# A change to a kernel

A Trainium2 kernel in Tile for eight cores. Each change is traced through the code before it is run; then its result is given, and at the end why.

## The inputs

From the reference program:

~~~python
D_MODEL = 1024
BATCH = 1
SEQ = 1024
DEPTH = 2
HEAD_DIM = 64
MIX_WIDTH = 1024
A_HEADS = 4
A_KV_HEADS = 2
B_HEADS = 4
B_QK_DIM = 32
B_V_DIM = 64
C_HEADS = 4
C_Q_LORA = 256
C_KV_LORA = 128
C_NOPE = 64
C_ROPE = 32
C_V_DIM = 64
D_HEADS = 4
DILATED_CONFIGS = ((128, 1), (512, 4), (2048, 16))
D_FF = 2816
GRID_W = 64
Q_BLOCK = 128
ROPE_THETA = 10000.0
NORM_EPS = 1e-6
IN_SPLITS = (
    A_HEADS * HEAD_DIM, A_KV_HEADS * HEAD_DIM, A_KV_HEADS * HEAD_DIM,
    B_HEADS * 2 * B_QK_DIM, B_HEADS * 2 * B_QK_DIM, B_HEADS * B_V_DIM,
    C_Q_LORA, C_KV_LORA, C_ROPE,
    D_HEADS * HEAD_DIM, D_HEADS * HEAD_DIM, D_HEADS * HEAD_DIM,
)
IN_WIDTH = sum(IN_SPLITS)
kernel_name = 'hybrid_parallel_heads_encoder'
_drawn_inputs = setup_float32
def setup_float32(seed: int = 0) -> dict:
    key = jax.random.key(0)
    ks = jax.random.split(key, 26)
    f32 = jnp.float32
    def nrm(k, shape, fan_in):
        return jax.random.normal(k, shape, f32) * fan_in ** -0.5
    def gain(k, n):
        return 1.0 + 0.02 * jax.random.normal(k, (DEPTH, n), f32)
    return {
        'x': jax.random.normal(ks[0], (BATCH, SEQ, D_MODEL), f32),
        'norm1_g': gain(ks[1], D_MODEL),
        'w_in': nrm(ks[2], (DEPTH, D_MODEL, IN_WIDTH), D_MODEL),
        'a_qn_g': gain(ks[3], HEAD_DIM),
        'a_kn_g': gain(ks[4], HEAD_DIM),
        'b_qn_g': gain(ks[5], B_QK_DIM),
        'b_kn_g': gain(ks[6], B_QK_DIM),
        'b_lam_q1': 0.1 * jax.random.normal(ks[7], (DEPTH, B_QK_DIM), f32),
        'b_lam_k1': 0.1 * jax.random.normal(ks[8], (DEPTH, B_QK_DIM), f32),
        'b_lam_q2': 0.1 * jax.random.normal(ks[9], (DEPTH, B_QK_DIM), f32),
        'b_lam_k2': 0.1 * jax.random.normal(ks[10], (DEPTH, B_QK_DIM), f32),
        'b_sub_g': gain(ks[11], B_V_DIM),
        'c_qa_g': gain(ks[12], C_Q_LORA),
        'c_kva_g': gain(ks[13], C_KV_LORA),
        'c_wqb': nrm(ks[14], (DEPTH, C_Q_LORA, C_HEADS * (C_NOPE + C_ROPE)), C_Q_LORA),
        'c_wkvb': nrm(ks[15], (DEPTH, C_KV_LORA, C_HEADS * (C_NOPE + C_V_DIM)), C_KV_LORA),
        'c_qn_g': gain(ks[16], C_NOPE + C_ROPE),
        'c_kn_g': gain(ks[17], C_NOPE + C_ROPE),
        'd_qn_g': gain(ks[18], HEAD_DIM),
        'd_kn_g': gain(ks[19], HEAD_DIM),
        'w_out': nrm(ks[20], (DEPTH, MIX_WIDTH, D_MODEL), MIX_WIDTH),
        'norm2_g': gain(ks[21], D_MODEL),
        'w_up': nrm(ks[22], (DEPTH, D_MODEL, 2 * D_FF), D_MODEL),
        'conv_w': nrm(ks[23], (DEPTH, 3, 2 * D_FF), 3),
        'conv_b': 0.02 * jax.random.normal(ks[24], (DEPTH, 2 * D_FF), f32),
        'w_down': nrm(ks[25], (DEPTH, D_FF, D_MODEL), D_FF),
    }
def setup_float32(seed=0):
    import zlib
    import numpy as np
    out = dict(_drawn_inputs(seed))
    spreads = {}
    factors = {'norm1_g': 2.96,
     'a_qn_g': 8.0,
     'a_kn_g': 8.0,
     'b_qn_g': 5.798,
     'b_kn_g': 5.506,
     'b_lam_k1': 2.882,
     'b_lam_q2': 5.293,
     'b_lam_k2': 8.0,
     'b_sub_g': 4.718,
     'c_qa_g': 8.0,
     'c_kva_g': 8.0,
     'c_qn_g': 8.0,
     'c_kn_g': 8.0,
     'd_qn_g': 8.0,
     'd_kn_g': 8.0,
     'norm2_g': 2.705,
     'conv_b': 2.761}
    for name, (base, spread) in spreads.items():
        noise = np.random.default_rng([zlib.crc32(name.encode()), seed]).standard_normal(out[name].shape)
        drawn = base * np.exp(spread * noise) if base else spread * noise
        out[name] = jnp.asarray(drawn.astype(out[name].dtype))
    for name, factor in factors.items():
        out[name] = (out[name] * factor).astype(out[name].dtype)
    return out
def setup_inputs():
    return {k: jnp.asarray(v).astype(jnp.bfloat16) for k, v in setup_float32(0).items()}
~~~

## The kernel

This version passes the check below.

~~~python
import math
from contextlib import ExitStack
import numpy as np
import concourse.bass as bass
from concourse import mybir
F16 = mybir.dt.float16
F32 = mybir.dt.float32
BF = mybir.dt.bfloat16
AF = mybir.ActivationFunctionType
OP = mybir.AluOpType
AX = mybir.AxisListType
P = 128
EPS = 1e-6
GROUPS = [list(range(8))]
RING = 15
MASKED = 30000.0
def input_shard_spec():
    return {"x": (None, ("core_a", "core_b", "hbm"), None)}
def _tables():
    pos = np.arange(1024, dtype=np.float64)
    freq = 1.0 / (10000.0 ** (np.arange(0, 32, 2, dtype=np.float64) / 32))
    def cs(ang):
        c, s = np.cos(ang), np.sin(ang)
        return np.concatenate([c, c], -1), np.concatenate([-s, s], -1)
    cr, sr = cs((pos // 64)[:, None] * freq)
    cc, sc = cs((pos % 64)[:, None] * freq)
    cm, sm = cs(pos[:, None] * freq)
    rope = np.concatenate([cr, cc, sr, sc, cm, sm], -1).astype(np.float32)
    slopes = 2.0 ** (-8.0 * np.arange(1, 9) / 8)
    d = np.abs(np.arange(1920)[None, :] - 896 - np.arange(128)[:, None])
    cnt = (d <= 64) * 1.0 + ((d <= 256) & (d % 4 == 0)) + (d % 16 == 0)
    lc = np.log(np.maximum(cnt, 1e-30))
    bias = np.zeros((128, 5, 1920), np.float32)
    bias[:, 0] = d
    for h in range(4):
        bias[:, 1 + h] = np.where(cnt > 0, slopes[4 + h] * d - lc, MASKED)
    return rope.reshape(8, 128, 192), bias.astype(np.float16)
def kernel(tc, ins, outs):
    nc = tc.nc
    with (
        tc.sbuf_pool(name="const", bufs=1) as cp,
        tc.sbuf_pool(name="ring", bufs=RING) as ring,
        tc.sbuf_pool(name="work", bufs=1) as wp,
        tc.psum_pool(name="psum", bufs=1) as pp,
    ):
        _body(tc, nc, ins, outs[0], cp, ring, wp, pp)
def _body(tc, nc, ins, out, cp, ring, wp, pp):
    V, S, G, T = nc.vector, nc.scalar, nc.gpsimd, nc.tensor
    pid_s = nc.sync.partition_id()
    pid_v = nc.vector.partition_id()
    rope_np, bias_np = _tables()
    rope_d = nc.inline_tensor(rope_np, name="rope_tab")
    bias_d = nc.inline_tensor(bias_np, name="bias_tab")
    id_d = nc.inline_tensor(np.eye(128, dtype=np.float16), name="ident_tab")
    idb_d = nc.inline_tensor(np.eye(128, dtype=np.float32).astype(mybir.dt.np(BF)), name="identb_tab")
    bigpool = [None]
    def big(name="big"):
        return bigpool[0].tile([P, 1024], F32, name=name, tag="big", bufs=3)
    def small16(name="sm16"):
        return pp.tile([P, 8, 128], F16, name=name, tag="sm", bufs=2)
    def small32(name="sm32"):
        return pp.tile([P, 512], F32, name=name, tag="sm", bufs=2)
    def t4(name="t4"):
        return wp.tile([P, 1024], F32, name=name, tag="t4", bufs=4)
    def t2(name="t2"):
        return wp.tile([P, 1024], F16, name=name, tag="t2", bufs=8)
    def tiny(n, name="tiny"):
        return wp.tile([P, n], F32, name=name, tag="tiny%d" % n, bufs=4)
    x16 = wp.tile([P, 1024], BF, name="x16", tag="t2", bufs=8)
    nc.sync.dma_start(out=x16[:], in_=ins["x"][0])
    ident = cp.tile([P, P], F16, name="ident")
    nc.sync.dma_start(out=ident[:], in_=id_d[:, :])
    def bload(name, n):
        t = cp.tile([P, 2, n], BF, name="g_" + name)
        nc.sync.dma_start(out=t[:], in_=ins[name][:, :].partition_broadcast(P))
        return t
    n1g = [None, None]
    n2g = [None, None]
    def nload(name, l):
        t = wp.tile([P, 1024], BF, name=name, tag="ng", bufs=2)
        nc.sync.dma_start(out=t[:], in_=ins[name][l].partition_broadcast(P))
        return t
    n1g[0] = nload("norm1_g", 0)
    def wload(view, shape):
        t = ring.tile([P, 2048], BF, name="w", tag="w")
        n = int(np.prod(shape))
        v = t[:, 0:n].rearrange("p (a b) -> p a b", a=shape[0])
        nc.sync.dma_start(out=v, in_=view)
        return v
    def wview(name, l, c0, c1, k0, k1):
        return ins[name][l].rearrange("(k p) n -> p k n", p=P)[:, k0:k1, c0:c1]
    xf = cp.tile([P, 1024], F32, name="xf")
    V.tensor_copy(xf[:], x16[:])
    rope = cp.tile([P, 192], F32, name="rope")
    nc.sync.dma_start(out=rope[:], in_=rope_d[bass.ds(pid_s, 1)].rearrange("a p n -> (a p) n"))
    gr = {}
    for nm, n in [("c_qa_g", 256), ("c_kva_g", 128), ("a_qn_g", 64), ("a_kn_g", 64), ("b_qn_g", 32), ("b_kn_g", 32),
                  ("c_qn_g", 96), ("c_kn_g", 96), ("d_qn_g", 64), ("d_kn_g", 64), ("b_sub_g", 64),
                  ("b_lam_q1", 32), ("b_lam_k1", 32), ("b_lam_q2", 32), ("b_lam_k2", 32)]:
        gr[nm] = bload(nm, n)
    biasB = cp.tile([P, 1024], F16, name="biasB")
    biasD = cp.tile([P, 4, 1024], F16, name="biasD")
    identb = cp.tile([P, P], BF, name="identb")
    cwraw = cp.tile([88, 4, 128], BF, name="cwraw")
    def late_loads():
        j0 = (7 - pid_s) * 128
        nc.sync.dma_start(out=biasB[:], in_=bias_d[:, 0, bass.ds(j0, 1024)])
        nc.sync.dma_start(out=biasD[:], in_=bias_d[:, 1:5, bass.ds(j0, 1024)])
        nc.sync.dma_start(out=identb[:], in_=idb_d[:, :])
        for l in range(2):
            nc.sync.dma_start(out=cwraw[44 * l:44 * l + 44, 0:3, :], in_=ins["conv_w"][l].rearrange("t (c p) -> c t p", p=P))
            nc.sync.dma_start(out=cwraw[44 * l:44 * l + 44, 3, :], in_=ins["conv_b"][l].rearrange("(c p) -> c p", p=P))
    eps = cp.tile([P, 1], F32, name="eps")
    V.memset(eps[:], EPS)
    mA = cp.tile([P, 258], F16, name="mA")
    mB = cp.tile([P, 516], F16, name="mB")
    mC = cp.tile([P, 1284], F16, name="mC")
    mD = cp.tile([P, 516], F16, name="mD")
    for m in (mA, mB, mC, mD):
        G.memset(m[:], 1.0)
    eA = cp.tile([P, 8, 258], F16, name="eA")
    eB = cp.tile([P, 8, 516], F16, name="eB")
    eC = cp.tile([P, 8, 772], F16, name="eC")
    eCl = cp.tile([P, 8, 512], F16, name="eCl")
    eD = cp.tile([P, 8, 516], F16, name="eD")
    hmine = cp.tile([P, 8, 2], F16, name="hmine")
    halo = cp.tile([P, 10, 16], F16, name="halo")
    G.memset(halo[:], 0.0)
    tabs = [None, None]
    C_a, S_a, C_m, S_m = rope[:, 0:64], rope[:, 64:128], rope[:, 128:160], rope[:, 160:192]
    def make_tables(l):
        d = {}
        TC = cp.tile([P, 6, 64], F32, name="TC%d" % l)
        TS = cp.tile([P, 6, 64], F32, name="TS%d" % l)
        for h0, h1, g, sc in ((0, 4, gr["a_qn_g"], -0.125), (4, 6, gr["a_kn_g"], 1.0)):
            nh = h1 - h0
            gs = cp.tile([P, 64], F32, name="gsA%d_%d" % (l, h0))
            G.tensor_scalar(gs[:], g[:, l, :], sc, None, OP.mult)
            G.tensor_tensor(TC[:, h0:h1, :], gs[:].unsqueeze(1).to_broadcast([P, nh, 64]),
                            C_a.unsqueeze(1).to_broadcast([P, nh, 64]), OP.mult)
            gsv = gs[:].rearrange("p (a x f) -> p a x f", a=2, x=2)
            sv = S_a.rearrange("p (a x f) -> p a x f", a=2, x=2)
            tv = TS[:].rearrange("p h (a x f) -> p h a x f", a=2, x=2)
            for xx in range(2):
                for aa in range(2):
                    G.tensor_tensor(tv[:, h0:h1, aa, xx, :], sv[:, aa, xx, :].unsqueeze(1).to_broadcast([P, nh, 16]),
                                    gsv[:, aa, 1 - xx, :].unsqueeze(1).to_broadcast([P, nh, 16]), OP.mult)
        d["TC"], d["TS"] = TC, TS
        gB = cp.tile([P, 8, 32], F32, name="gB%d" % l)
        gB0 = cp.tile([P, 32], F32, name="gB0%d" % l)
        G.tensor_tensor(gB0[:], gr["b_qn_g"][:, l, :], gr["b_kn_g"][:, l, :], OP.mult)
        for h in range(4):
            G.tensor_scalar(gB[:, 2 * h:2 * h + 2, :], gB0[:].unsqueeze(1).to_broadcast([P, 2, 32]),
                            -(32 ** -0.5) * 2.0 ** (h + 1), None, OP.mult)
        gD = cp.tile([P, 64], F32, name="gD%d" % l)
        G.tensor_tensor(gD[:], gr["d_qn_g"][:, l, :], gr["d_kn_g"][:, l, :], OP.mult)
        G.tensor_scalar(gD[:], gD[:], -0.125, None, OP.mult)
        gC = cp.tile([P, 96], F32, name="gC%d" % l)
        G.tensor_scalar(gC[:], gr["c_qn_g"][:, l, :], -(96 ** -0.5), None, OP.mult)
        gCk = cp.tile([P, 32], F32, name="gCk%d" % l)
        G.tensor_copy(gCk[:], gr["c_kn_g"][:, l, 64:96])
        for nm, gg in (("q", gC[:, 64:96]), ("k", gCk[:])):
            a = cp.tile([P, 32], F32, name="mC%s%d" % (nm, l))
            b = cp.tile([P, 32], F32, name="mS%s%d" % (nm, l))
            G.tensor_tensor(a[:], gg, C_m, OP.mult)
            G.tensor_tensor(b[:, 0:16], gg[:, 16:32], S_m[:, 0:16], OP.mult)
            G.tensor_tensor(b[:, 16:32], gg[:, 0:16], S_m[:, 16:32], OP.mult)
            d["mC" + nm], d["mS" + nm] = a, b
        gCn = cp.tile([P, 64], F32, name="gCn%d" % l)
        G.tensor_tensor(gCn[:], gC[:, 0:64], gr["c_kn_g"][:, l, 0:64], OP.mult)
        li = 0.8 - 0.6 * math.exp(-0.3 * l)
        gsub = cp.tile([P, 64], F32, name="gsub%d" % l)
        G.tensor_scalar(gsub[:], gr["b_sub_g"][:, l, :], 1.0 - li, None, OP.mult)
        lam2 = cp.tile([P, 2, 32], F32, name="lam2%d" % l)
        G.tensor_tensor(lam2[:, 0, :], gr["b_lam_q1"][:, l, :], gr["b_lam_k1"][:, l, :], OP.mult)
        G.tensor_tensor(lam2[:, 1, :], gr["b_lam_q2"][:, l, :], gr["b_lam_k2"][:, l, :], OP.mult)
        d.update(gB=gB, gD=gD, gCn=gCn, gsub=gsub, lam2=lam2, li=li)
        tabs[l] = d
    def lam_tables(l):
        if True:
            d = tabs[l]
            ls = cp.tile([P, 2], F32, name="ls%d" % l)
            V.reduce_sum(out=ls[:], in_=d["lam2"][:], axis=AX.X)
            S.activation(ls[:], ls[:], AF.Exp)
            lv = cp.tile([P, 2], F32, name="lv%d" % l)
            V.memset(lv[:], 1.0)
            V.scalar_tensor_tensor(lv[:, 1:2], ls[:, 1:2], -d["li"], ls[:, 0:1], OP.add, OP.subtract)
            d["lamv"] = lv
    cw = cp.tile([P, 4, 88], F32, name="cw")
    def conv_tables():
        ps = pp.tile([P, 4, 128], BF, name="cwT", tag="sm", bufs=2)
        for t in range(4):
            T.transpose(ps[:, t, 0:88], cwraw[:, t, :], identb[0:88, 0:88])
        V.tensor_copy(cw[:], ps[:, :, 0:88])
    def rstd_of(ss, n, dim, name):
        r = wp.tile([P, n], F32, name=name, tag="rstd%d" % n, bufs=4)
        S.activation(r[:], ss, AF.Ln, bias=eps[:], scale=1.0 / dim)
        S.activation(r[:], r[:], AF.Exp, scale=-0.5)
        return r
    def row_rstd():
        ss = tiny(2, "ss")
        for hf in range(2):
            sq = t4("sqx")
            S.activation(sq[:, 0:512], xf[:, hf * 512:hf * 512 + 512], AF.Square, accum_out=ss[:, hf:hf + 1])
        s1 = tiny(1, "s1")
        V.tensor_tensor(s1[:], ss[:, 0:1], ss[:, 1:2], OP.add)
        return rstd_of(s1[:], 1, 1024, "rx")
    def transposes(dst_ps, src16, n, width=128):
        for i in range(n):
            T.transpose(dst_ps[0:width, i, :], src16[:, i * width:(i + 1) * width], ident[:])
    def to_T(src, dst, off):
        for hf in range(2):
            ps = small16()
            for i in range(4):
                T.transpose(ps[:, i, :], src[:, (4 * hf + i) * 128:(4 * hf + i + 1) * 128], ident[:])
            if hf:
                S.activation(dst[:, 4:8, off:off + 128], ps[:, 0:4, :], AF.Copy)
            else:
                V.tensor_copy(dst[:, 0:4, off:off + 128], ps[:, 0:4, :])
    def norm1(l):
        r = row_rstd()
        if l == 0:
            h = t4("h32")
            V.scalar_tensor_tensor(h[:], xf[:], r[:], n1g[l][:], OP.mult, OP.mult)
            hi = t2("h_hi")
            S.activation(hi[:], h[:], AF.Copy)
            lo = t2("h_lo")
            V.tensor_tensor(lo[:], h[:], hi[:], OP.subtract)
            parts = [hi, lo]
        else:
            hi = t2("h_hi")
            V.scalar_tensor_tensor(hi[:], xf[:], r[:], n1g[l][:], OP.mult, OP.mult)
            parts = [hi]
        res = []
        for i, p_ in enumerate(parts):
            ht = wp.tile([P, 8, 130], F16, name="hT%d" % i, tag="hT%d" % i, bufs=1)
            to_T(p_, ht, 0)
            res.append(ht)
        return res
    def hilo(src, n, l, name):
        hi = t2(name + "hi")
        S.activation(hi[:, 0:n], src, AF.Copy)
        if l:
            return [hi]
        lo = t2(name + "lo")
        V.tensor_tensor(lo[:, 0:n], src, hi[:, 0:n], OP.subtract)
        return [hi, lo]
    def qT_tile(n, name):
        return wp.tile([P, n, 128], F16, name=name, tag=name, bufs=1)
    def layer(l):
        d = tabs[l]
        ctx = ExitStack()
        hT = norm1(l)
        n2g[l] = nload("norm2_g", l)
        def proj(ps, cols, parts):
            width = sum(c1 - c0 for c0, c1, _ in cols)
            ws = []
            for kh in range(2):
                t = ring.tile([P, 2048], BF, name="w", tag="w")
                v = t[:, 0:4 * width].rearrange("p (a b) -> p a b", a=4)
                o = 0
                for c0, c1, _ in cols:
                    nc.sync.dma_start(out=v[:, :, o:o + c1 - c0], in_=wview("w_in", l, c0, c1, 4 * kh, 4 * kh + 4))
                    o += c1 - c0
                ws.append(v)
            n = len(parts) * 8
            o = 0
            if len(cols) == 1:
                c0, c1, off = cols[0]
                i = 0
                for k in range(8):
                    for h_ in parts:
                        T.matmul(ps[:, off:off + c1 - c0], lhsT=h_[:, k, 0:128], rhs=ws[k // 4][:, k % 4, :],
                                 start=i == 0, stop=i == n - 1)
                        i += 1
            else:
                for c0, c1, off in cols:
                    i = 0
                    for k in range(8):
                        for h_ in parts:
                            T.matmul(ps[:, off:off + c1 - c0], lhsT=h_[:, k, 0:128],
                                     rhs=ws[k // 4][:, k % 4, o:o + c1 - c0], start=i == 0, stop=i == n - 1)
                            i += 1
                    o += c1 - c0
        jp = ctx.enter_context(tc.sbuf_pool(name="proj", bufs=1, reuse_waits="tile"))
        bigctx = ExitStack()
        bigpool[0] = bigctx.enter_context(tc.psum_pool(name="bigp", bufs=1, reuse_waits="tile"))
        b0 = big("pCA")
        proj(b0[:, 0:512], [(1280, 1696, 0)], hT)
        ssc = tiny(4, "ssc")
        sq = t4("sqc")
        for i, (a, b) in enumerate(((0, 256), (256, 384), (384, 416))):
            S.activation(sq[:, a:b], b0[:, a:b], AF.Square, accum_out=ssc[:, i:i + 1])
        rq = rstd_of(ssc[:, 0:1], 1, 256, "rcq")
        rk = rstd_of(ssc[:, 1:2], 1, 128, "rck")
        cl = jp.tile([P, 416], F32, name="cl", tag="n32", bufs=2)
        V.scalar_tensor_tensor(cl[:, 0:256], b0[:, 0:256], rq[:], gr["c_qa_g"][:, l, :], OP.mult, OP.mult)
        V.scalar_tensor_tensor(cl[:, 256:384], b0[:, 256:384], rk[:], gr["c_kva_g"][:, l, :], OP.mult, OP.mult)
        S.activation(cl[:, 384:416], b0[:, 384:416], AF.Copy)
        clp = hilo(cl[:, 0:384], 384, l, "cl")
        clT = []
        for i, c_ in enumerate(clp):
            ps = small16()
            transposes(ps, c_, 3)
            t = qT_tile(3, "clT%d" % i)
            V.tensor_copy(t[:], ps[:, 0:3, :])
            clT.append(t)
        proj(b0[:, 512:1024], [(0, 512, 0)], hT)
        psA = b0[:, 512:1024]
        sqA = t4("sqA")
        S.activation(sqA[:, 0:384], psA[:, 0:384], AF.Square)
        ssA = tiny(6, "ssA")
        V.reduce_sum(out=ssA[:], in_=sqA[:, 0:384].rearrange("p (h d) -> p h d", h=6), axis=AX.X)
        rA = rstd_of(ssA[:], 6, 64, "rA")
        nA = jp.tile([P, 6, 64], F32, name="nA", tag="n32", bufs=2)
        V.tensor_tensor(nA[:], psA[:, 0:384].rearrange("p (h d) -> p h d", h=6),
                        rA[:].unsqueeze(2).to_broadcast([P, 6, 64]), OP.mult)
        S.activation(mA[:, 128:258].rearrange("p (h e) -> p h e", h=2)[:, :, 0:64],
                     psA[:, 384:512].rearrange("p (h d) -> p h d", h=2), AF.Copy)
        t1 = jp.tile([P, 6, 64], F32, name="t1", tag="r1", bufs=1)
        r2 = jp.tile([P, 6, 64], F32, name="r2", tag="r2", bufs=1)
        V.tensor_tensor(t1[:], nA[:], d["TC"][:], OP.mult)
        nv = nA[:].rearrange("p h (a x f) -> p (h a) x f", a=2, x=2)
        tv = d["TS"][:].rearrange("p h (a x f) -> p (h a) x f", a=2, x=2)
        rv = r2[:].rearrange("p h (a x f) -> p (h a) x f", a=2, x=2)
        for xx in range(2):
            G.tensor_tensor(rv[:, :, xx, :], nv[:, :, 1 - xx, :], tv[:, :, xx, :], OP.mult)
        qk = t2("qkA")
        V.tensor_tensor(qk[:, 0:256].rearrange("p (g v d) -> p v g d", g=2, v=2),
                        t1[:, 0:4, :].rearrange("p (v g) d -> p v g d", v=2),
                        r2[:, 0:4, :].rearrange("p (v g) d -> p v g d", v=2), OP.add)
        V.tensor_tensor(qk[:, 256:384].rearrange("p (h d) -> p h d", h=2), t1[:, 4:6, :], r2[:, 4:6, :], OP.add)
        ps = small16()
        transposes(ps, qk, 3)
        S.activation(mA[:, 0:128], ps[:, 2, :], AF.Copy)
        qTA = qT_tile(2, "qTA")
        V.tensor_copy(qTA[:], ps[:, 0:2, :])
        b1 = big("pBD")
        proj(b1[:, 0:512], [(512, 1024, 0)], hT)
        def plain_qk(ps_, nh, dh, gq, m, nm):
            sq_ = t4("sq" + nm)
            S.activation(sq_[:, 0:512], ps_, AF.Square)
            ss_ = tiny(2 * nh, "ss" + nm)
            V.reduce_sum(out=ss_[:], in_=sq_[:, 0:512].rearrange("p (h d) -> p h d", d=dh), axis=AX.X)
            r_ = rstd_of(ss_[:], 2 * nh, dh, "r" + nm)
            n_ = jp.tile([P, 256], F32, name="n" + nm, tag="n32", bufs=2)
            pv = ps_.rearrange("p (h d) -> p h d", d=dh)
            o16 = t2("qk" + nm)
            V.tensor_tensor(o16[:, 256:512].rearrange("p (h d) -> p h d", d=dh), pv[:, nh:, :],
                            r_[:, nh:].unsqueeze(2).to_broadcast([P, nh, dh]), OP.mult)
            V.tensor_tensor(n_[:].rearrange("p (h d) -> p h d", d=dh), pv[:, 0:nh, :],
                            r_[:, 0:nh].unsqueeze(2).to_broadcast([P, nh, dh]), OP.mult)
            G.tensor_tensor(o16[:, 0:256].rearrange("p (h d) -> p h d", d=dh),
                            n_[:].rearrange("p (h d) -> p h d", d=dh),
                            gq, OP.mult)
            ps2 = small16()
            for i in (2, 3, 0, 1):
                T.transpose(ps2[:, i, :], o16[:, i * 128:(i + 1) * 128], ident[:])
            S.activation(m[:, 0:256].rearrange("p (a b) -> p a b", a=2), ps2[:, 2:4, :], AF.Copy)
            q_ = qT_tile(2, "qT" + nm)
            V.tensor_copy(q_[:], ps2[:, 0:2, :])
            return q_
        qTB = plain_qk(b1[:, 0:512], 8, 32, d["gB"][:], mB, "B")
        b2 = big("pVC")
        proj(b2[:, 0:512], [(1024, 1280, 0), (2208, 2464, 256)], [hT[0]])
        S.activation(mB[:, 256:516].rearrange("p (h e) -> p h e", h=4)[:, :, 0:64],
                     b2[:, 0:256].rearrange("p (h d) -> p h d", h=4), AF.Copy)
        S.activation(mD[:, 256:516].rearrange("p (h e) -> p h e", h=4)[:, :, 0:64],
                     b2[:, 256:512].rearrange("p (h d) -> p h d", h=4), AF.Copy)
        proj(b1[:, 512:1024], [(1696, 2208, 0)], hT)
        qTD = plain_qk(b1[:, 512:1024], 4, 64, d["gD"][:].unsqueeze(1).to_broadcast([P, 4, 64]), mD, "D")
        cwq = cp.tile([P, 2, 384], BF, name="cwq", tag="cwq")
        nc.sync.dma_start(out=cwq[:], in_=ins["c_wqb"][l].rearrange("(k p) n -> p k n", p=P))
        cwkv = cp.tile([P, 512], BF, name="cwkv", tag="cwkv")
        nc.sync.dma_start(out=cwkv[:], in_=ins["c_wkvb"][l])
        if l == 0:
            late_loads()
        b3 = big("pC2")
        nT = len(clT)
        i = 0
        for k in range(2):
            for t in clT:
                T.matmul(b3[:, 0:384], lhsT=t[:, k, :], rhs=cwq[:, k, :], start=i == 0, stop=i == 2 * nT - 1)
                i += 1
        for i, t in enumerate(clT):
            T.matmul(b3[:, 512:1024], lhsT=t[:, 2, :], rhs=cwkv[:], start=i == 0, stop=i == nT - 1)
        kvv = b3[:, 512:1024].rearrange("p (h e) -> p h e", h=4)
        qcv = b3[:, 0:384].rearrange("p (h e) -> p h e", h=4)
        S.activation(mC[:, 512:772].rearrange("p (h e) -> p h e", h=4)[:, :, 0:64], kvv[:, :, 64:128], AF.Copy)
        sqC = t4("sqC")
        S.activation(sqC[:, 0:384], b3[:, 0:384], AF.Square)
        S.activation(sqC[:, 384:640].rearrange("p (h e) -> p h e", h=4), kvv[:, :, 0:64], AF.Square)
        ss8 = tiny(8, "ss8")
        V.reduce_sum(out=ss8[:, 4:8], in_=sqC[:, 384:640].rearrange("p (h e) -> p h e", h=4), axis=AX.X)
        V.reduce_sum(out=ss8[:, 0:4], in_=sqC[:, 0:384].rearrange("p (h e) -> p h e", h=4), axis=AX.X)
        V.tensor_scalar(ss8[:, 4:8], ss8[:, 4:8], ssc[:, 2:3], None, OP.add)
        r8 = rstd_of(ss8[:], 8, 96, "r8")
        qn = jp.tile([P, 4, 96], F32, name="qn", tag="qn", bufs=1)
        kn = jp.tile([P, 4, 96], F32, name="kn", tag="kn", bufs=1)
        rot = jp.tile([P, 2, 32], F32, name="rot", tag="rot", bufs=1)
        G.tensor_tensor(rot[:, 0, :], cl[:, 384:416], d["mCk"][:], OP.mult)
        G.tensor_tensor(rot[:, 1, 0:16], cl[:, 400:416], d["mSk"][:, 0:16], OP.mult)
        G.tensor_tensor(rot[:, 1, 16:32], cl[:, 384:400], d["mSk"][:, 16:32], OP.mult)
        G.tensor_tensor(rot[:, 0, :], rot[:, 0, :], rot[:, 1, :], OP.add)
        G.tensor_tensor(kn[:, :, 64:96], rot[:, 0:1, :].to_broadcast([P, 4, 32]),
                        r8[:, 4:8].unsqueeze(2).to_broadcast([P, 4, 32]), OP.mult)
        V.tensor_tensor(kn[:, :, 0:64], kvv[:, :, 0:64], r8[:, 4:8].unsqueeze(2).to_broadcast([P, 4, 64]), OP.mult)
        kparts = hilo(kn[:].rearrange("p h e -> p (h e)"), 384, l, "kC")
        for i, kp in enumerate(kparts):
            ps = small16()
            transposes(ps, kp, 4, 96)
            off = 0 if i == 0 else 772
            S.activation(mC[0:96, off:off + 512].rearrange("p (a b) -> p a b", a=4), ps[0:96, 0:4, :], AF.Copy)
        V.tensor_tensor(qn[:], qcv, r8[:, 0:4].unsqueeze(2).to_broadcast([P, 4, 96]), OP.mult)
        qf = jp.tile([P, 4, 96], F32, name="qf", tag="qf", bufs=1)
        qr = jp.tile([P, 4, 32], F32, name="qr", tag="qr", bufs=1)
        G.tensor_tensor(qf[:, :, 0:64], qn[:, :, 0:64], d["gCn"][:].unsqueeze(1).to_broadcast([P, 4, 64]), OP.mult)
        V.tensor_tensor(qf[:, :, 64:96], qn[:, :, 64:96], d["mCq"][:].unsqueeze(1).to_broadcast([P, 4, 32]), OP.mult)
        for xx in range(2):
            V.tensor_tensor(qr[:, :, 16 * xx:16 * xx + 16], qn[:, :, 80 - 16 * xx:96 - 16 * xx],
                            d["mSq"][:, 16 * xx:16 * xx + 16].unsqueeze(1).to_broadcast([P, 4, 16]), OP.mult)
        V.tensor_tensor(qf[:, :, 64:96], qf[:, :, 64:96], qr[:], OP.add)
        qparts = hilo(qf[:].rearrange("p h e -> p (h e)"), 384, l, "qC")
        qTC = []
        for i, qp in enumerate(qparts):
            ps = small16()
            transposes(ps, qp, 4, 96)
            t = qT_tile(4, "qTC%d" % i)
            V.tensor_copy(t[0:96], ps[0:96, 0:4, :])
            qTC.append(t)
        ctx.close()
        sends = [(eA, mA[:, :]), (eB, mB[:, :]), (eD, mD[:, :]), (eC, mC[:, 0:772])]
        if l == 0:
            sends.append((eCl, mC[:, 772:1284]))
        with tc.collective(replica_groups=GROUPS, shared_outs=[e[:] for e, _ in sends], sems=len(sends)) as cc:
            incs = []
            for i, (e, m) in enumerate(sends):
                incs.append(cc.remote_dma_broadcast_einops(e[:], m, remote_sem=cc.sems[i], repeat="R p f -> S p R f"))
            for i, (e, m) in enumerate(sends):
                cc.wait_inc(cc.sems[i], incs[i], acquire=[e[:]])
        lam_tables(l)
        if l == 0:
            conv_tables()
            make_tables(1)
        mix = t2("mix")
        obf = wp.tile([P, 4, 64], F32, name="obf", tag="obf", bufs=1)
        def unit_pair(specs, biases, vofs, ev, fin, slope=1.0):
            st = [big("S") for _ in specs]
            for hf in range(2):
                n = len(specs[0])
                for ti in range(n):
                    for s_, sp in zip(st, specs):
                        lh, rf = sp[ti]
                        T.matmul(s_[:, hf * 512:hf * 512 + 512].rearrange("p (r k) -> p r k", r=4), lhsT=lh, rhs=rf(hf),
                                 start=ti == 0, stop=ti == n - 1)
            o = small32("O")
            for i, (s_, b_) in enumerate(zip(st, biases)):
                ng = tiny(1, "ng")
                if b_ is None:
                    V.tensor_reduce(out=ng[:], in_=s_[:], op=OP.min, axis=AX.X)
                    src = s_
                else:
                    src = t4("Sb")
                    V.tensor_tensor_reduce(out=src[:], in0=s_[:], in1=b_, scale=slope, scalar=3e38, op0=OP.add,
                                           op1=OP.min, accum_out=ng[:])
                p_ = t2("p")
                S.activation(p_[:], src[:], AF.Exp, bias=ng[:], scale=-1.0)
                pt_ps = small16("pt")
                transposes(pt_ps, p_, 8)
                pt = wp.tile([P, 8, 128], F16, name="pT", tag="t2", bufs=8)
                if i:
                    S.activation(pt[:], pt_ps[:], AF.Copy)
                else:
                    V.tensor_copy(pt[:], pt_ps[:])
                for j in range(8):
                    T.matmul(o[:, 128 * i:128 * i + 65], lhsT=pt[:, j, :], rhs=ev[:, j, vofs[i]:vofs[i] + 65],
                             start=j == 0, stop=j == 7)
            ov = o[:, 0:256].rearrange("p (i e) -> p i e", i=2)
            rec = tiny(2, "rec")
            V.reciprocal(rec[:], ov[:, :, 64])
            fin(ov, rec)
        def fin_to(dst):
            def f(ov, rec):
                V.tensor_tensor(dst, ov[:, :, 0:64], rec[:].unsqueeze(2).to_broadcast([P, 2, 64]), OP.mult)
            return f
        for g in range(2):
            specs = []
            for v in range(2):
                r0 = 64 * v
                specs.append([(qTA[r0:r0 + 64, g, :], lambda hf, r0=r0: eA[r0:r0 + 64, 4 * hf:4 * hf + 4, 0:128])])
            dst = mix[:, 0:256].rearrange("p (v g d) -> p v g d", v=2, g=2)[:, :, g, :]
            unit_pair(specs, [None, None], [128, 193], eA, fin_to(dst))
        for h in range(4):
            specs = []
            for s2 in range(2):
                r0 = 64 * (h % 2) + 32 * s2
                c = h // 2
                specs.append([(qTB[r0:r0 + 32, c, :],
                               lambda hf, r0=r0, c=c: eB[r0:r0 + 32, 4 * hf:4 * hf + 4, 128 * c:128 * c + 128])])
            def finB(ov, rec, h=h):
                V.tensor_tensor(rec[:], rec[:], d["lamv"][:], OP.mult)
                tb = wp.tile([P, 64], F32, name="tb", tag="tb", bufs=2)
                V.tensor_scalar(tb[:], ov[:, 0, 0:64], rec[:, 0:1], None, OP.mult)
                V.scalar_tensor_tensor(obf[:, h, :], ov[:, 1, 0:64], rec[:, 1:2], tb[:], OP.mult, OP.add)
            unit_pair(specs, [biasB[:]] * 2, [256 + 65 * h] * 2, eB, finB, 2.0 ** -(h + 1))
        for c in range(2):
            specs = []
            for v in range(2):
                r0 = 64 * v
                specs.append([(qTD[r0:r0 + 64, c, :],
                               lambda hf, r0=r0, c=c: eD[r0:r0 + 64, 4 * hf:4 * hf + 4, 128 * c:128 * c + 128])])
            dst = mix[:, 768 + 128 * c:896 + 128 * c].rearrange("p (i e) -> p i e", i=2)
            unit_pair(specs, [biasD[:, 2 * c, :], biasD[:, 2 * c + 1, :]], [256 + 65 * (2 * c), 256 + 65 * (2 * c + 1)], eD,
                      fin_to(dst))
        sqB = t4("sqB")
        S.activation(sqB[:, 0:256], obf[:].rearrange("p h e -> p (h e)"), AF.Square)
        ssB = tiny(4, "ssB")
        V.reduce_sum(out=ssB[:], in_=sqB[:, 0:256].rearrange("p (h e) -> p h e", h=4), axis=AX.X)
        rB = rstd_of(ssB[:], 4, 64, "rB4")
        G.tensor_tensor(obf[:], obf[:], rB[:].unsqueeze(2).to_broadcast([P, 4, 64]), OP.mult)
        G.tensor_tensor(mix[:, 256:512].rearrange("p (h e) -> p h e", h=4), obf[:],
                        d["gsub"][:].unsqueeze(1).to_broadcast([P, 4, 64]), OP.mult)
        for c in range(2):
            specs = []
            for v in range(2):
                h = 2 * c + v
                kh = lambda hf, h=h: eC[0:96, 4 * hf:4 * hf + 4, 128 * h:128 * h + 128]
                terms = [(qTC[0][0:96, h, :], kh)]
                if l == 0:
                    kl = lambda hf, h=h: eCl[0:96, 4 * hf:4 * hf + 4, 128 * h:128 * h + 128]
                    terms += [(qTC[1][0:96, h, :], kh), (qTC[0][0:96, h, :], kl)]
                specs.append(terms)
            dst = mix[:, 512 + 128 * c:640 + 128 * c].rearrange("p (i e) -> p i e", i=2)
            unit_pair(specs, [None, None], [512 + 65 * (2 * c), 512 + 65 * (2 * c + 1)], eC, fin_to(dst))
        mixT = wp.tile([P, 8, 128], F16, name="mixT", tag="t2", bufs=8)
        to_T(mix, mixT, 0)
        bo = big("pO")
        for hf in range(2):
            for kh in range(2):
                w = wload(wview("w_out", l, 512 * hf, 512 * hf + 512, 4 * kh, 4 * kh + 4), [4, 512])
                for k in range(4):
                    T.matmul(bo[:, 512 * hf:512 * hf + 512], lhsT=mixT[:, 4 * kh + k, :], rhs=w[:, k, :],
                             start=kh == 0 and k == 0, stop=kh == 1 and k == 3)
            V.tensor_tensor(xf[:, 512 * hf:512 * hf + 512], xf[:, 512 * hf:512 * hf + 512],
                            bo[:, 512 * hf:512 * hf + 512], OP.add)
        r = row_rstd()
        h2 = t2("h2")
        V.scalar_tensor_tensor(h2[:], xf[:], r[:], n2g[l][:], OP.mult, OP.mult)
        if l == 0:
            n1g[1] = nload("norm1_g", 1)
        h2T = wp.tile([P, 8, 130], F16, name="h2T", tag="hT1", bufs=1)
        to_T(h2, h2T, 1)
        V.tensor_copy(hmine[:], h2T[:, :, 1:129:127])
        with tc.collective(replica_groups=GROUPS, shared_outs=[halo[:, 1:9, :]], sems=1) as cc:
            inc = cc.remote_dma_broadcast_einops(halo[:, 1:9, :], hmine[:].rearrange("p k e -> p (k e)"),
                                                 remote_sem=cc.sems[0], repeat="R p f -> S p R f")
            cc.wait_inc(cc.sems[0], inc, acquire=[halo[:, 1:9, :]])
        V.tensor_copy(h2T[:, :, 0:1], halo[:, bass.ds(pid_v, 1), :].rearrange("p a (k e) -> p (a k) e", e=2)[:, :, 1:2])
        V.tensor_copy(h2T[:, :, 129:130],
                      halo[:, bass.ds(pid_v + 2, 1), :].rearrange("p a (k e) -> p (a k) e", e=2)[:, :, 0:1])
        fp = ctx.enter_context(tc.sbuf_pool(name="ffn", bufs=1, reuse_waits="tile"))
        bigctx.close()
        fpp = ctx.enter_context(tc.psum_pool(name="ffnp", bufs=1, reuse_waits="tile"))
        gT = fp.tile([P, 22, 128], F16, name="gT", tag="gT", bufs=1)
        for it in range(11):
            wg = wload(wview("w_up", l, 256 * it, 256 * it + 256, 0, 8), [8, 256])
            wv = wload(wview("w_up", l, 2816 + 256 * it, 2816 + 256 * it + 256, 0, 8), [8, 256])
            u16 = fp.tile([P, 4, 128], F16, name="u16", tag="u16", bufs=2)
            for side, w in enumerate((wg, wv)):
                pu = fpp.tile([P, 512], F32, name="pU", tag="pU", bufs=6)
                for c in range(2):
                    reg = pu[:, 130 * c:130 * c + 130]
                    for k in range(8):
                        T.matmul(reg, lhsT=w[:, k, 128 * c:128 * c + 128], rhs=h2T[:, k, :], start=k == 0, stop=k == 7)
                ts_ = []
                for c in range(2):
                    reg = pu[:, 130 * c:130 * c + 130]
                    ch = 44 * l + 22 * side + 2 * it + c
                    t = fp.tile([P, 128], F32, name="ct", tag="ct", bufs=10)
                    ts_.append(t)
                    S.activation(t[:], reg[:, 1:129], AF.Identity, bias=cw[:, 3, ch:ch + 1], scale=cw[:, 1, ch:ch + 1])
                for c, t in enumerate(ts_):
                    reg = pu[:, 130 * c:130 * c + 130]
                    ch = 44 * l + 22 * side + 2 * it + c
                    V.scalar_tensor_tensor(t[:], reg[:, 0:128], cw[:, 0, ch:ch + 1], t[:], OP.mult, OP.add)
                    V.scalar_tensor_tensor(u16[:, 2 * side + c, :], reg[:, 2:130], cw[:, 2, ch:ch + 1], t[:], OP.mult, OP.add)
            sg = fp.tile([P, 2, 128], F16, name="sg", tag="sg", bufs=2)
            S.activation(sg[:], u16[:, 0:2, :], AF.Silu)
            V.tensor_tensor(gT[:, 2 * it:2 * it + 2, :], sg[:], u16[:, 2:4, :], OP.mult)
        bds = [fpp.tile([P, 512], F32, name="pDn%d" % hf, tag="pU", bufs=6) for hf in range(2)]
        for it in range(11):
            w = wload(wview("w_down", l, 0, 1024, 2 * it, 2 * it + 2), [2, 1024])
            for k in range(2):
                for hf in range(2):
                    T.matmul(bds[hf][:], lhsT=gT[:, 2 * it + k, :], rhs=w[:, k, 512 * hf:512 * hf + 512],
                             start=it == 0 and k == 0, stop=it == 10 and k == 1)
        ys = []
        for hf in range(2):
            if l == 0:
                V.tensor_tensor(xf[:, 512 * hf:512 * hf + 512], xf[:, 512 * hf:512 * hf + 512], bds[hf][:], OP.add)
            else:
                y = wp.tile([P, 512], BF, name="y", tag="t2", bufs=8)
                V.tensor_tensor(y[:], xf[:, 512 * hf:512 * hf + 512], bds[hf][:], OP.add)
                ys.append(y)
        ctx.close()
        return ys
    make_tables(0)
    layer(0)
    yt = layer(1)
    ys = []
    for hf, e in enumerate((eB, eD)):
        y = yt[hf]
        ev = e[:].rearrange("p r f -> p (r f)").bitcast(BF)[:, 0:4096].rearrange("p (r f) -> p r f", r=8)
        ys.append((y, ev))
    with tc.collective(replica_groups=GROUPS, shared_outs=[ev for _, ev in ys], sems=2) as cc:
        incs = [cc.remote_dma_broadcast_einops(ev, y[:], remote_sem=cc.sems[i], repeat="R p f -> S p R f")
                for i, (y, ev) in enumerate(ys)]
        for i, (y, ev) in enumerate(ys):
            cc.wait_inc(cc.sems[i], incs[i], acquire=[ev])
    for i, (y, ev) in enumerate(ys):
        nc.sync.dma_start(out=out[0].rearrange("(r p) n -> p r n", p=P)[:, :, 512 * i:512 * i + 512], in_=ev)
~~~

## The check

Each version is built for the chip and then run in the instruction-level simulator with its race detector on. The run must end, and the outputs must be finite and agree with the reference within bounds. A version can fail by a data race, a semaphore race, a deadlock, NaN or inf, wrong values, a read of memory that it has not written, or a refusal by the build. The simulator fills memory that was never written with NaN and refuses most reads of bytes that still belong to an earlier tile. Tile gives a tile its slot at its first write; tiles of one tag take their slots in the order in which the code first writes them, while other ready work may be reordered; a deadlock over slots is found when the kernel is built.

## Change 1, to the kernel above

~~~diff
--- before.py
+++ after.py
@@ -61,12 +61,12 @@
     def small32(name="sm32"):
         return pp.tile([P, 512], F32, name=name, tag="sm", bufs=2)
     def t4(name="t4"):
-        return wp.tile([P, 1024], F32, name=name, tag="t4", bufs=4)
+        return wp.tile([P, 1024], F32, name=name, tag="t4", bufs=2)
     def t2(name="t2"):
-        return wp.tile([P, 1024], F16, name=name, tag="t2", bufs=8)
+        return wp.tile([P, 1024], F16, name=name, tag="t2", bufs=5)
     def tiny(n, name="tiny"):
         return wp.tile([P, n], F32, name=name, tag="tiny%d" % n, bufs=4)
-    x16 = wp.tile([P, 1024], BF, name="x16", tag="t2", bufs=8)
+    x16 = wp.tile([P, 1024], BF, name="x16", tag="t2", bufs=5)
     nc.sync.dma_start(out=x16[:], in_=ins["x"][0])
     ident = cp.tile([P, P], F16, name="ident")
     nc.sync.dma_start(out=ident[:], in_=id_d[:, :])
@@ -444,95 +444,123 @@
             make_tables(1)
         mix = t2("mix")
         obf = wp.tile([P, 4, 64], F32, name="obf", tag="obf", bufs=1)
-        def unit_pair(specs, biases, vofs, ev, fin, slope=1.0):
-            st = [big("S") for _ in specs]
-            for hf in range(2):
-                n = len(specs[0])
-                for ti in range(n):
-                    for s_, sp in zip(st, specs):
-                        lh, rf = sp[ti]
-                        T.matmul(s_[:, hf * 512:hf * 512 + 512].rearrange("p (r k) -> p r k", r=4), lhsT=lh, rhs=rf(hf),
-                                 start=ti == 0, stop=ti == n - 1)
-            o = small32("O")
-            for i, (s_, b_) in enumerate(zip(st, biases)):
-                ng = tiny(1, "ng")
-                if b_ is None:
-                    V.tensor_reduce(out=ng[:], in_=s_[:], op=OP.min, axis=AX.X)
-                    src = s_
+        def qview(t_, r0, n, c):
+            return t_[r0:r0 + n, c, :]
+        def kview(e, r0, n, c0):
+            return lambda hf: e[r0:r0 + n, 4 * hf:4 * hf + 4, c0:c0 + 128]
+        def put(dst, last=False):
+            def f(o):
+                if last:
+                    rec = tiny(1, "rec")
+                    V.reciprocal(rec[:], o[:, 64:65])
+                    V.tensor_scalar(dst, o[:, 0:64], rec[:], None, OP.mult)
+                    return
+                ob = wp.tile([P, 65], F32, name="ob", tag="ob", bufs=4)
+                V.tensor_copy(ob[:], o[:, 0:65])
+                G.tensor_tensor(dst, ob[:, 0:64], ob[:, 64:65].to_broadcast([P, 64]), OP.divide)
+            return f
+        def putB(h, s2):
+            def f(o):
+                ob = wp.tile([P, 65], F32, name="ob", tag="ob", bufs=4)
+                V.tensor_copy(ob[:], o[:, 0:65])
+                if s2 == 0:
+                    G.tensor_tensor(obf[:, h, :], ob[:, 0:64], ob[:, 64:65].to_broadcast([P, 64]), OP.divide)
                 else:
-                    src = t4("Sb")
-                    V.tensor_tensor_reduce(out=src[:], in0=s_[:], in1=b_, scale=slope, scalar=3e38, op0=OP.add,
-                                           op1=OP.min, accum_out=ng[:])
-                p_ = t2("p")
-                S.activation(p_[:], src[:], AF.Exp, bias=ng[:], scale=-1.0)
-                pt_ps = small16("pt")
-                transposes(pt_ps, p_, 8)
-                pt = wp.tile([P, 8, 128], F16, name="pT", tag="t2", bufs=8)
-                if i:
-                    S.activation(pt[:], pt_ps[:], AF.Copy)
-                else:
-                    V.tensor_copy(pt[:], pt_ps[:])
-                for j in range(8):
-                    T.matmul(o[:, 128 * i:128 * i + 65], lhsT=pt[:, j, :], rhs=ev[:, j, vofs[i]:vofs[i] + 65],
-                             start=j == 0, stop=j == 7)
-            ov = o[:, 0:256].rearrange("p (i e) -> p i e", i=2)
-            rec = tiny(2, "rec")
-            V.reciprocal(rec[:], ov[:, :, 64])
-            fin(ov, rec)
-        def fin_to(dst):
-            def f(ov, rec):
-                V.tensor_tensor(dst, ov[:, :, 0:64], rec[:].unsqueeze(2).to_broadcast([P, 2, 64]), OP.mult)
+                    tb = wp.tile([P, 64], F32, name="tb", tag="tb", bufs=2)
+                    G.tensor_tensor(tb[:], ob[:, 0:64], ob[:, 64:65].to_broadcast([P, 64]), OP.divide)
+                    G.tensor_scalar(tb[:], tb[:], d["lamv"][:, 1:2], None, OP.mult)
+                    G.tensor_tensor(obf[:, h, :], obf[:, h, :], tb[:], OP.add)
             return f
+        tA, tB, tC, tD = [], [], [], []
         for g in range(2):
-            specs = []
             for v in range(2):
-                r0 = 64 * v
-                specs.append([(qTA[r0:r0 + 64, g, :], lambda hf, r0=r0: eA[r0:r0 + 64, 4 * hf:4 * hf + 4, 0:128])])
-            dst = mix[:, 0:256].rearrange("p (v g d) -> p v g d", v=2, g=2)[:, :, g, :]
-            unit_pair(specs, [None, None], [128, 193], eA, fin_to(dst))
+                h = 2 * v + g
+                tA.append(dict(terms=[(qview(qTA, 64 * v, 64, g), kview(eA, 64 * v, 64, 0))], bias=None, slope=1.0,
+                               ev=eA, vo=128 + 65 * v, fin=put(mix[:, 64 * h:64 * h + 64])))
         for h in range(4):
-            specs = []
             for s2 in range(2):
                 r0 = 64 * (h % 2) + 32 * s2
                 c = h // 2
-                specs.append([(qTB[r0:r0 + 32, c, :],
-                               lambda hf, r0=r0, c=c: eB[r0:r0 + 32, 4 * hf:4 * hf + 4, 128 * c:128 * c + 128])])
-            def finB(ov, rec, h=h):
-                V.tensor_tensor(rec[:], rec[:], d["lamv"][:], OP.mult)
-                tb = wp.tile([P, 64], F32, name="tb", tag="tb", bufs=2)
-                V.tensor_scalar(tb[:], ov[:, 0, 0:64], rec[:, 0:1], None, OP.mult)
-                V.scalar_tensor_tensor(obf[:, h, :], ov[:, 1, 0:64], rec[:, 1:2], tb[:], OP.mult, OP.add)
-            unit_pair(specs, [biasB[:]] * 2, [256 + 65 * h] * 2, eB, finB, 2.0 ** -(h + 1))
-        for c in range(2):
-            specs = []
-            for v in range(2):
-                r0 = 64 * v
-                specs.append([(qTD[r0:r0 + 64, c, :],
-                               lambda hf, r0=r0, c=c: eD[r0:r0 + 64, 4 * hf:4 * hf + 4, 128 * c:128 * c + 128])])
-            dst = mix[:, 768 + 128 * c:896 + 128 * c].rearrange("p (i e) -> p i e", i=2)
-            unit_pair(specs, [biasD[:, 2 * c, :], biasD[:, 2 * c + 1, :]], [256 + 65 * (2 * c), 256 + 65 * (2 * c + 1)], eD,
-                      fin_to(dst))
-        sqB = t4("sqB")
-        S.activation(sqB[:, 0:256], obf[:].rearrange("p h e -> p (h e)"), AF.Square)
-        ssB = tiny(4, "ssB")
-        V.reduce_sum(out=ssB[:], in_=sqB[:, 0:256].rearrange("p (h e) -> p h e", h=4), axis=AX.X)
-        rB = rstd_of(ssB[:], 4, 64, "rB4")
-        G.tensor_tensor(obf[:], obf[:], rB[:].unsqueeze(2).to_broadcast([P, 4, 64]), OP.mult)
-        G.tensor_tensor(mix[:, 256:512].rearrange("p (h e) -> p h e", h=4), obf[:],
-                        d["gsub"][:].unsqueeze(1).to_broadcast([P, 4, 64]), OP.mult)
-        for c in range(2):
-            specs = []
-            for v in range(2):
-                h = 2 * c + v
-                kh = lambda hf, h=h: eC[0:96, 4 * hf:4 * hf + 4, 128 * h:128 * h + 128]
-                terms = [(qTC[0][0:96, h, :], kh)]
-                if l == 0:
-                    kl = lambda hf, h=h: eCl[0:96, 4 * hf:4 * hf + 4, 128 * h:128 * h + 128]
-                    terms += [(qTC[1][0:96, h, :], kh), (qTC[0][0:96, h, :], kl)]
-                specs.append(terms)
-            dst = mix[:, 512 + 128 * c:640 + 128 * c].rearrange("p (i e) -> p i e", i=2)
-            unit_pair(specs, [None, None], [512 + 65 * (2 * c), 512 + 65 * (2 * c + 1)], eC, fin_to(dst))
-        mixT = wp.tile([P, 8, 128], F16, name="mixT", tag="t2", bufs=8)
+                tB.append(dict(terms=[(qview(qTB, r0, 32, c), kview(eB, r0, 32, 128 * c))], bias=biasB[:],
+                               slope=2.0 ** -(h + 1), ev=eB, vo=256 + 65 * h, fin=putB(h, s2)))
+        for h in range(4):
+            c, v = h // 2, h % 2
+            tD.append(dict(terms=[(qview(qTD, 64 * v, 64, c), kview(eD, 64 * v, 64, 128 * c))], bias=biasD[:, h, :],
+                           slope=1.0, ev=eD, vo=256 + 65 * h, fin=put(mix[:, 768 + 64 * h:832 + 64 * h])))
+            terms = [(qview(qTC[0], 0, 96, h), kview(eC, 0, 96, 128 * h))]
+            if l == 0:
+                terms += [(qview(qTC[1], 0, 96, h), kview(eC, 0, 96, 128 * h)),
+                          (qview(qTC[0], 0, 96, h), kview(eCl, 0, 96, 128 * h))]
+            tC.append(dict(terms=terms, bias=None, slope=1.0, ev=eC, vo=512 + 65 * h,
+                           fin=put(mix[:, 512 + 64 * h:576 + 64 * h], h == 3)))
+        tiles = tA + tB
+        for h in range(4):
+            tiles += [tD[h], tC[h]]
+        NT = len(tiles)
+        def e_S(u):
+            u["s"] = big("S")
+            n = len(u["terms"])
+            for hf in range(2):
+                for ti, (lh, rf) in enumerate(u["terms"]):
+                    T.matmul(u["s"][:, hf * 512:hf * 512 + 512].rearrange("p (r k) -> p r k", r=4), lhsT=lh, rhs=rf(hf),
+                             start=ti == 0, stop=ti == n - 1)
+        def e_R(u):
+            u["ng"] = tiny(1, "ng")
+            s_ = u["s"]
+            if u["bias"] is None:
+                V.tensor_reduce(out=u["ng"][:], in_=s_[:], op=OP.min, axis=AX.X)
+            else:
+                V.tensor_tensor_reduce(out=s_[:], in0=s_[:], in1=u["bias"], scale=u["slope"], scalar=3e38, op0=OP.add,
+                                       op1=OP.min, accum_out=u["ng"][:])
+        def e_E(u):
+            u["p"] = wp.tile([P, 1024], F16, name="p", tag="pp", bufs=3)
+            S.activation(u["p"][:], u["s"][:], AF.Exp, bias=u["ng"][:], scale=-1.0)
+        def e_X(u):
+            u["o"] = small32("pto")
+            ptv = u["o"][:].bitcast(F16).rearrange("p (k q) -> p k q", k=8)
+            u["ptv"] = ptv
+            for i in range(8):
+                T.transpose(ptv[:, i, :], u["p"][:, i * 128:(i + 1) * 128], ident[:])
+        def e_C(u, act):
+            u["pt"] = wp.tile([P, 8, 128], F16, name="pT", tag="pT", bufs=3)
+            if act:
+                S.activation(u["pt"][:], u["ptv"], AF.Copy)
+            else:
+                V.tensor_copy(u["pt"][:], u["ptv"])
+        def e_PV(u):
+            for j in range(8):
+                T.matmul(u["o"][:, 0:65], lhsT=u["pt"][:, j, :], rhs=u["ev"][:, j, u["vo"]:u["vo"] + 65],
+                         start=j == 0, stop=j == 7)
+        def subnorm():
+            sqB = t4("sqB")
+            S.activation(sqB[:, 0:256], obf[:].rearrange("p h e -> p (h e)"), AF.Square)
+            ssB = tiny(4, "ssB")
+            V.reduce_sum(out=ssB[:], in_=sqB[:, 0:256].rearrange("p (h e) -> p h e", h=4), axis=AX.X)
+            rB = rstd_of(ssB[:], 4, 64, "rB4")
+            G.tensor_tensor(obf[:], obf[:], rB[:].unsqueeze(2).to_broadcast([P, 4, 64]), OP.mult)
+            G.tensor_tensor(mix[:, 256:512].rearrange("p (h e) -> p h e", h=4), obf[:],
+                            d["gsub"][:].unsqueeze(1).to_broadcast([P, 4, 64]), OP.mult)
+        def tile_at(t):
+            return tiles[t] if 0 <= t < NT else None
+        ET = mybir.EngineType
+        with tc.manual_schedule(engines={ET.PE, ET.DVE, ET.Activation}):
+            for t in range(-2, NT + 2):
+                if tile_at(t - 2):
+                    e_PV(tiles[t - 2])
+                if tile_at(t):
+                    e_E(tiles[t])
+                if tile_at(t + 1):
+                    e_R(tiles[t + 1])
+                if tile_at(t - 2):
+                    tiles[t - 2]["fin"](tiles[t - 2]["o"])
+                if tile_at(t - 1):
+                    e_X(tiles[t - 1])
+                    e_C(tiles[t - 1], t % 5 in (0, 2, 4))
+                if tile_at(t + 2):
+                    e_S(tiles[t + 2])
+                if t == 15:
+                    subnorm()
+        mixT = wp.tile([P, 8, 128], F16, name="mixT", tag="t2", bufs=5)
         to_T(mix, mixT, 0)
         bo = big("pO")
         for hf in range(2):
@@ -599,7 +627,7 @@
             if l == 0:
                 V.tensor_tensor(xf[:, 512 * hf:512 * hf + 512], xf[:, 512 * hf:512 * hf + 512], bds[hf][:], OP.add)
             else:
-                y = wp.tile([P, 512], BF, name="y", tag="t2", bufs=8)
+                y = wp.tile([P, 512], BF, name="y", tag="t2", bufs=5)
                 V.tensor_tensor(y[:], xf[:, 512 * hf:512 * hf + 512], bds[hf][:], OP.add)
                 ys.append(y)
         ctx.close()
~~~

### Trace

1. Hunks, in order.
- `t4` goes from `bufs=4` to `bufs=2`. `t2` and `x16` go from 8 to 5.
- `unit_pair` and `fin_to` go. In come 20 tile records, stage functions `e_S` to `e_PV`, finishers `put` and `putB`, `subnorm`, and a software pipeline under `tc.manual_schedule` for PE, DVE and Activation. New SBUF tags are `pp` (3), `pT` (3) and `ob` (4). PSUM tag `sm` now holds `pto`, shared by the transposes and the PV result. Biased scores are rewritten in place in PSUM tag `big`.
- `mixT` and `y` follow tag `t2` at 5.

2. Tag `t2` with five slots: can live tiles fill it? Code order in layer 0 is x16, h_hi, h_lo, clhi, cllo, qkA, qkB, qkD, kC pair, qC pair, mix, mixT, h2. Each is consumed by transposes soon after its write; the longest-lived, `mix`, spans only the pipeline, where `p` and `pT` have their own tags. Pairs such as hi and lo need two slots. In layer 1 the two `y` tiles stay live to the final collective and nothing in `t2` follows them. Five slots suffice.

3. Tag `t4` with two slots: `row_rstd` writes two `sqx`, neither read by a later instruction, as `accum_out` goes to `ss`. `h32` then takes a freed slot and feeds hi and lo. `sqc`, `sqA`, `sqB`, `sqC` and the `plain_qk` squares are each read once or never. The old heavy user, `src = t4("Sb")`, is gone. No tile holds its slot while needing a third.

4. SBUF space in bytes per partition: freed are 2 x 4096 + 3 x 2048 = 14336. Added are 3 x 2048 + 3 x 2048 + 4 x 260 = 13328. Even with each `ob` rounded to 288 the addition is 13440, so the total shrinks. PSUM is unchanged: 3 `big` tiles of 4 KiB are 6 banks, 2 `sm` tiles are 2.

5. Record contents against the old specs. A: old destination view `(v g d)` at `g` gives head 2v+g; new `h = 2 * v + g` matches, with `vo` 128 or 193. B: r0 = 64(h%2)+32 s2, c = h//2, slope 2^-(h+1), `vo` 256+65h, as before. D: head h = 2c+v, bias `biasD[:, h, :]`, `vo` 256+65h. C: 512+65h, with three terms in layer 0 in the old order. `kview` takes its arguments as parameters, so no late binding of loop variables arises. NT = 4 + 8 + 8 = 20.

6. Loop by hand.
- t=-2: only `e_S(0)`. t=-1: R(0), S(1). t=0: E(0), R(1), S(2).
- t=1: E(1), R(2), X(0), C(0), S(3). t=2: PV(0), E(2), R(3), fin(0), X(1), C(1), S(4).
- t=10: PV(8), E(10), R(11), fin(8), X(9), C(9), S(12).
- t=20: PV(18), fin(18), X(19), C(19). t=21: PV(19), fin(19).
Every stage runs once per tile, and `tile_at` guards both ends.

7. Does a fixed order on three engines close a cycle over `big`? S(3) at t=1 needs the slot of tile 0, whose last reader E(0) was written at t=0 and needs R(0) of t=-1. In general S(t+2) needs E(t-1), earlier on ACT. PE's X(t-1) needs E(t-1), also of the earlier trip; its `sm` slot was tile t-3's, freed by fin(t-3) at trip t-1. DVE's fin(t-2) needs PV(t-2), which stands at the head of the same PE trip and needs C(t-2) of the previous trip. C(t-1) needs X(t-1), which waits on nothing later in ACT or DVE. Every edge points to an earlier position, so there is no cycle.

8. `ob` has 4 slots: DVE's copy waits for GpSimd to finish the tile four back. GpSimd's divides need `ob` and earlier writes only. `make_tables(1)` on GpSimd ahead of them waits on loads and gains only. That can stall DVE but cannot loop.

9. One bank holds both transposes and PV in `pto`. `ptv` is 8 x 128 x 2 B = 2048 B, exactly the bank. PV writes fp32 columns 0 to 64 over it. Could PV overwrite before the copy reads? `lhsT=u["pt"]` depends on C, the only reader of the transposes, so PV comes after it through data. Stale accumulation bits: the Trainium skill's PSUM page says `first_mm` clears the bank's bits over the written quadrants and overwrites; `start=j == 0` supplies it. `fin` reads just columns 0:65, all written. Only one accumulation group is open in that bank.

10. In-place reduce: `out=s_[:], in0=s_[:], in1=u["bias"]`. The PSUM page allows VectorE one PSUM tensor input and 4-byte writes; `in0` is the sole PSUM input, the bias lies in SBUF, and the output is fp32. Indices match element for element, and a PSUM operand excludes the two-port mode, so no half overtakes another. E then reads `u["s"]` after R through both `s` and `ng`. For A and C the scores stay raw, as before.

11. Row tiles: the PSUM page forbids two different row tiles on one bank at a time. Each `s` is written by records of a single partition range, and its slot's previous matmuls are separated by E. `pto` is written by full 128-row operations. Neighbouring S matmuls at rows 0 and 64 go to different `big` tiles.

12. GpSimd operands: `ob`, `tb`, `obf`, `mix`, `d["lamv"]` are all SBUF; `o` is copied by DVE first, so no PSUM reaches GpSimd. Whether `OP.divide` is accepted there the Trainium skill does not say; nothing printed excludes it, so it stays a residual build risk. The denominator is the ones column of the gathered operand summed over exp values whose row maximum is 1, so it is at least about 1.

13. `putB`: old value was o0/sum0 + lv1 * o1/sum1 with `lv[:,0]=1`. New code writes the first to `obf`, scales the second by `lamv[:, 1:2]` and adds: same value. Record s2=0 precedes s2=1 in `tB`, so `obf` is written before it is read. B occupies indices 4 to 11; the last fin falls at t=13, and `subnorm` at t=15 reads all four heads.

14. Last tile: `h == 3` is `tC[3]`, index 19, using `rec` from `tiny1` (4 slots). `ng` lives from R to E, about one trip, so its four slots hold. `mixT` transposes read all 1024 columns of `mix`: A 0:256, B 256:512, C 512:768, D 768:1024 are all written.

15. Weighing: no certain fault appears. The riskiest new access is PV over the transposed bank in `pto`, closed by `lhsT=u["pt"][:, j, :]` together with `start=j == 0`. The remaining doubt is the divide on GpSimd and the builder's handling of the manual block, neither contradicted by a printed line. The forecast is a pass.

Verdict before the run: it passes the check (chance of passing: 84 in 100).

### Result

The version was refused by the build.

~~~text
AssertionError: tensor_tensor on nc.gpsimd: divide with in0 dt.float32, in1 dt.float32 and out dt.float16 has no Pool-engine datapath: with a floating-point out the Pool engine runs only pow, or add, subtract and mult on floating-point inputs (neuron-cc: NCC_IBIR766 "the Pool engine only supports pow/add/subtract/mult for float TensorTensor", or NCC_IXCG966 / NCC_IXCG083 when in0 is a 32- or 64-bit integer); use nc.vector.tensor_tensor
~~~

## Trying a fix

The message refuses a `tensor_tensor` on `nc.gpsimd`: divide, float32 inputs, float16 out. That is `G.tensor_tensor(dst, ob[:, 0:64], ...)` in `put`, where `dst` is a slice of the float16 `mix`; the first finisher traced is `fin(0)` at t=2. The change set it off by replacing DVE's reciprocal and multiply with `OP.divide` on GpSimd. Step 12 left that as a doubt. The two divides in `putB` make the same slip: their float32 outs are floating-point too, and the message allows only pow, add, subtract and mult there. A repair must supply 1/sum before GpSimd works. DVE already reads `o` from PSUM in each finisher, so it can put the reciprocal into column 64 of `ob`; the wide work then stays on GpSimd as a mult.

~~~diff
--- before.py
+++ after.py
@@ -457,16 +457,18 @@
                     return
                 ob = wp.tile([P, 65], F32, name="ob", tag="ob", bufs=4)
-                V.tensor_copy(ob[:], o[:, 0:65])
-                G.tensor_tensor(dst, ob[:, 0:64], ob[:, 64:65].to_broadcast([P, 64]), OP.divide)
+                V.tensor_copy(ob[:, 0:64], o[:, 0:64])
+                V.reciprocal(ob[:, 64:65], o[:, 64:65])
+                G.tensor_tensor(dst, ob[:, 0:64], ob[:, 64:65].to_broadcast([P, 64]), OP.mult)
             return f
         def putB(h, s2):
             def f(o):
                 ob = wp.tile([P, 65], F32, name="ob", tag="ob", bufs=4)
-                V.tensor_copy(ob[:], o[:, 0:65])
+                V.tensor_copy(ob[:, 0:64], o[:, 0:64])
+                V.reciprocal(ob[:, 64:65], o[:, 64:65])
                 if s2 == 0:
-                    G.tensor_tensor(obf[:, h, :], ob[:, 0:64], ob[:, 64:65].to_broadcast([P, 64]), OP.divide)
+                    G.tensor_tensor(obf[:, h, :], ob[:, 0:64], ob[:, 64:65].to_broadcast([P, 64]), OP.mult)
                 else:
                     tb = wp.tile([P, 64], F32, name="tb", tag="tb", bufs=2)
-                    G.tensor_tensor(tb[:], ob[:, 0:64], ob[:, 64:65].to_broadcast([P, 64]), OP.divide)
+                    G.tensor_tensor(tb[:], ob[:, 0:64], ob[:, 64:65].to_broadcast([P, 64]), OP.mult)
                     G.tensor_scalar(tb[:], tb[:], d["lamv"][:, 1:2], None, OP.mult)
                     G.tensor_tensor(obf[:, h, :], obf[:, h, :], tb[:], OP.add)
~~~

All three Pool divides become mults with float32 inputs, a form the message allows and `plain_qk` already uses into float16. Both writes to `ob` cover disjoint columns and read written columns of `o`; no tile, slot or byte is added, and the extra DVE instruction stands beside the copy, so the stage order keeps its direction. The sum is at least about 1, so the reciprocal is finite. What remains is a fault the early refusal hid, in the manual block or a later Pool operation. Chance of passing: 85 in 100.

The patched version passed the check.

The run confirms that the three mults and DVE's reciprocal build, that the simulator reports no race or deadlock, and that the values hold; the patched version was not run on a chip. The patch cures the fault and adds no ordering beyond the data's. It gives up the Pool divide itself, at one more DVE instruction in each finisher that uses `ob`; the pipeline, `ob` and the smaller buffers stay. No further divide is printed. The try's sentence that a repair must supply 1/sum before GpSimd works is too strong: the normalisation can also stay wholly on VectorE, with `V.reciprocal` and a multiply, as the `last` branch of `put` does.

## Why change 1 failed

The deciding rule comes from the message: what Pool may run in a `tensor_tensor` depends on the operation and the dtypes, and a floating-point output admits no divide. Operands in SBUF do not lift that. Before the change these lines were safe because the softmax normalisation ran on VectorE, with `V.reciprocal(rec[:], ov[:, :, 64])` and multiplies.

On a chip. The build refuses this version, so no program exists and nothing reaches a chip.

The trace in hindsight. Step 12 went wrong. It checked that `ob`, `tb`, `obf` and `mix` lie in SBUF, then wrote of `OP.divide` that "nothing printed excludes it". Legality of memory was checked; legality of the operation on Pool was left as a residual risk, and the forecast was still a pass. Step 15 built on this and was wrong to say that "no certain fault appears" and to rank PV over the transposed bank as the riskiest access: the three divides were the certain fault.

The exact rule is a fact of the build, which the refusal prints. The code gave a warning beforehand: every `G.tensor_tensor` in the passing kernel uses `OP.mult` or `OP.add`. The divide was thus a new operation for that engine, at three call sites, and deserved more than a residual doubt at the end of step 15.

A smaller slip is in step 2, where `x16` and `mixT` are counted among tiles consumed by transposes; `V.tensor_copy(xf[:], x16[:])` consumes the first and the `w_out` matmuls the second. Step 3 says that `sqC` is read once or never, but two `V.reduce_sum` instructions read it. The slot conclusions are unaffected. The order, bank and slot arguments of steps 7 to 9 fit the patched version, which passed with the pipeline, `ob` and the reduced buffers kept.

To carry over. When a change moves elementwise work to GpSimd, check the operation itself as well as the operands' memory: a `tensor_tensor` there with a floating-point output may only be pow, or add, subtract or mult on floating-point inputs, so `divide` is refused. An operation the kernel has never used on that engine is the one to question first.
